# A change to a kernel

A Trainium2 kernel in raw Bass. Each change is traced through the code before it is run; then its result is given, and at the end why.

## The inputs

From the reference program:

~~~python
D_MODEL = 1024
BATCH = 1
SEQ = 256
DEPTH = 1
CHUNK = 64
EPS = 1e-6
RWKV_HEAD = 64
RWKV_HEADS = 8
RWKV_WIDTH = RWKV_HEADS * RWKV_HEAD
DECAY_LORA = 64
ICLR_LORA = 64
GATE_LORA = 128
GN_EPS = 64e-5
MLSTM_HEADS = 4
MLSTM_DK = 64
MLSTM_DV = 128
MLSTM_QK = MLSTM_HEADS * MLSTM_DK
MLSTM_WIDTH = MLSTM_HEADS * MLSTM_DV
CONV_WIDTH = 4
GATE_SOFTCAP = 15.0
MIX_WIDTH = RWKV_WIDTH + MLSTM_WIDTH
RWKV_COLS = 3 * RWKV_WIDTH + DECAY_LORA + ICLR_LORA + GATE_LORA
MLSTM_COLS = 2 * MLSTM_QK + 2 * MLSTM_WIDTH + 2 * MLSTM_HEADS
IN_COLS = RWKV_COLS + MLSTM_COLS
N_GROUPS = 4
EXPERTS_PER_GROUP = 8
N_EXPERTS = N_GROUPS * EXPERTS_PER_GROUP
TOP_K = 2
D_EXPERT = 256
DEPTH_2 = 2
N_EVEN = (DEPTH_2 + 1) // 2
N_ODD = DEPTH_2 // 2
GLA_HEADS = 4
GLA_DK = 64
GLA_DV = 128
GLA_RANK = 16
GLA_TAU = 16.0
GLA_CHUNK = 64
GLA_QK = GLA_HEADS * GLA_DK
GLA_V = GLA_HEADS * GLA_DV
SWA_HEADS = 8
SWA_KV_HEADS = 2
SWA_HEAD_DIM = 64
SWA_GROUP = SWA_HEADS // SWA_KV_HEADS
WINDOW = 128
def setup_inputs(seed=0):
    out = dict(first_inputs(seed))
    for name, value in second_inputs(seed + 1).items():
        if name != "x":
            out[name + "_2"] = value
    return out
def setup_inputs(seed=0):
    import zlib
    import numpy as np
    out = dict(_drawn_inputs(seed))
    spreads = {}
    factors = {'ada_b': 4.535,
     'mix_norm_w': 8.0,
     'rwkv_w_up': 25.304,
     'rwkv_k_k': 200.0,
     'rwkv_k_a': 4.478,
     'rwkv_gn_w': 64.0,
     'rwkv_gn_b': 200.0,
     'mlstm_conv_b': 200.0,
     'mlstm_i_b': 64.0,
     'mlstm_hn_w': 64.0,
     'ffn_norm_w': 34.528,
     'moe_b_group': 64.0,
     'moe_b_router': 64.0,
     'final_norm_w': 2.718,
     'gla_b_gate_2': 8.0,
     'gla_norm_w_2': 23.933,
     'attn_sinks_2': 200.0,
     'rwkv_w0': 8.0,
     'mlstm_conv_w': 8.0,
     'mlstm_f_b': 8.0,
     'ada_b_2': 2.956,
     'rel_bias_2': 20.594,
     'pool_scale_2': 5.947}
    for name, (base, spread) in spreads.items():
        noise = np.random.default_rng([zlib.crc32(name.encode()), seed]).standard_normal(out[name].shape)
        drawn = base * np.exp(spread * noise) if base else spread * noise
        out[name] = __import__('jax').numpy.asarray(drawn.astype(out[name].dtype))
    for name, factor in factors.items():
        out[name] = (out[name] * factor).astype(out[name].dtype)
    return out
~~~

## The kernel

This version passes the check below. Parts that the changes do not touch are left out, as marked.

~~~python
from contextlib import ExitStack
import concourse.bass as bass
from concourse import mybir
F32 = mybir.dt.float32
BF16 = mybir.dt.bfloat16
F32R = mybir.dt.float32r
I32 = mybir.dt.int32
ALU = mybir.AluOpType
ACT = mybir.ActivationFunctionType
AX_X = mybir.AxisListType.X
P = 128
D = 1024
SEQ = 256
TT = SEQ // P
KT = D // P
CH = 64
# ... lines 17 to 24 left out
SLOT = 2048
RING = 8
# ... lines 27 to 50 left out
SWA_H = 8
N_BUCKETS, MAX_DIST, WINDOW = 32, 128, 128
BIG = -1e30
STEP = {
# ... lines 55 to 89 left out
    "z.o1": 10,
    "z.o0": 7,
# ... lines 92 to 94 left out
    "l1.sd1": 8,
    "l1.sd0": 4,
    "l0.sd1": 8,
    "l0.sd0": 4,
    "q.sd1": 8,
    "q.sd0": 4,
    "c.ident": 7, "c.zeros": 22, "n.rstd0": 1, "n.rstd1": 2, "c.masks": 49, "m.rs": 1, "r.zero": 9, "r.rkp": 5, "r.kh": 6, "r.kend": 7,   "y.free": 2, "y.const": 12,   "f.rstd0": 1,
    "bn.rstd0": 1, "f.rstd1": 2, "bn.rstd1": 2, "bp.zero": 4, "bp.len": 10, "bg.rs": 1,
      "c.sig": 1, "n.sq0": 1, "n.sq1": 2, "n.row0": 3, "n.row1": 4, "n.a": 8, "w.col7": 1, "w.col8": 2,
    "m.lf": 4, "w.col9": 3, "m.sig": 5, "w.col10": 4, "w.col11": 5, "m.exp": 7, "w.col12": 6, "w.col0": 7,
    "w.col1": 8, "w.col2": 9, "w.col3": 10, "w.col4": 11, "w.col5": 12, "w.col6": 13,
# ... lines 106 to 112 stand in the diff
    48, "m.s": 50,  "r.sq": 2,    "r.pend": 13, "r.bh": 14,
    "r.bend": 15, "r.q": 18, "r.bon": 19, "i.done": 56, "y.sub0": 3, "y.var0": 6, "y.done0": 10, "y.sub1": 13,
    "y.var1": 16, "y.done1": 20, "o.gate": 1, "o.x0": 5, "q.ss0": 1, "q.xn0": 2, "o.x1": 9, "q.ss1": 3,
# ... lines 116 to 122 stand in the diff
    "l1.ss1": 3, "l1.xn1": 4, "l1.mod": 4, "l1.vh": 6, "l1.v": 8, "l1.x0": 12, "z.ss0": 2,
# ... lines 124 to 130 stand in the diff
        self.eng, self.sem, self.n = eng, sem, n
    def link(self, ins):
        self.n += 1
        ins.then_inc(self.sem, 1)
        self.eng.wait_ge(self.sem, self.n)
    def mark(self, ins):
        self.n += 1
        ins.then_inc(self.sem, 1)
    def at(self, name):
        assert STEP[name] == self.n, (name, self.n)
def program(nc, A, out):
    ctx = ExitStack()
    with ctx:
        def sb(name, shape, dt=F32):
            return ctx.enter_context(nc.sbuf_tensor(name, shape, dt))
        def sem(name):
            return ctx.enter_context(nc.semaphore(name))
        ps = ctx.enter_context(nc.psum_tensor("ps", [P, 8, 512], F32))
# ... lines 149 to 156 left out
        hT, hT_lo = sb_twice("hT", [P, KT, SEQ])
        ring, ring_lo = sb_twice("ring", [P, RING, SLOT])
# ... lines 159 to 163 left out
        def area(kb, words):
            return arena[:, int(kb * KB):int(kb * KB) + words]
# ... lines 166 to 180 left out
        state = area(58, 2048).rearrange("p (c i v) -> p c i v", c=4, i=4)
# ... lines 182 to 189 left out
        ident = sb("ident", [P, P])
        ones = sb("ones", [P, P])
# ... lines 192 to 223 left out
        v = {s: sem("v_" + s) for s in "c n w m r i s p y o q e f bn bp bg bs bo l0 pn pp l1 z".split()}
        a = {s: sem("a_" + s) for s in "c n w m r i s o q e f bn bp bg bs bo l0 pn l1 z".split()}
        g = {s: sem("g_" + s) for s in "c n m r y q f bn bp bg pp".split()}
        t = {s: sem("t_" + s) for s in "n w m r i o q e bn bg bs bo l0 pn pp l1".split()}
        ring_in = [sem(f"ring_in{i}") for i in range(RING)]
        x_in, c_in, prm_in, col_in, par_in, gate_in, row_in = (
            sem(n) for n in ("x_in", "c_in", "prm_in", "col_in", "par_in", "gate_in", "row_in"))
        ada_done = sem("ada_done")
        t_win = sem("t_win")
        s_out = sem("s_out")
        wout_in = sem("wout_in")
        t_ada, t_as, t_u, t_ds, t_y, t_out = (sem(n) for n in ("t_ada", "t_as", "t_u", "t_ds", "t_y", "t_out"))
# ... lines 236 to 310 left out
        svt = area(16, 256).rearrange("p (a n) -> p a n", a=TT)
        glr_t = arena[0:16, 17 * KB:18 * KB]
        swm = area(18, 64)
# ... lines 314 to 316 left out
        at = area(54, 1024).rearrange("p (a h t) -> p a h t", a=TT, h=4)
# ... lines 318 to 322 left out
        gsq = area(78, 1024).rearrange("p (a n) -> p a n", a=TT)
        sc = area(40, 8 * 384).rearrange("p (h k) -> p h k", h=8)
        p_t = area(52, 24 * P).rearrange("p (j q) -> p j q", j=24)
        bias8 = area(83, 8 * 256).rearrange("p (h k) -> p h k", h=8)
        hots = arena[0:64, 30 * KB:30 * KB + 384]
# ... lines 328 to 333 stand in the diff
        short = area(36.5, 64).rearrange("p (g t) -> p g t", g=4)
        pcnt, pcnti = area(56, 16), area(56.5, 16).bitcast(mybir.dt.int32)
        mod3_acc = [wup[:, :, :].rearrange("p j n -> p (j n)"), gate2[0][:, :], gate2[3][:, :]]
        mod1_slot = [macc[:, 1, :], macc[:, 0, :], gate1[:, 0, :], gate1[:, 1, :]]
        mod1_acc = [macc[:, 2, :], wup[:, :, :].rearrange("p j n -> p (j n)"), area(8, D)]
# ... lines 339 to 346 left out
        gT_hi = gate1_r[:, :, :].rearrange("p v n -> p (v n)").rearrange("p (k t) -> p k t", k=KT)
# ... lines 348 to 350 left out
        over_in = [sem(f"over_in{i}") for i in range(3)]
        third_in = [sem(f"third_in{i}") for i in range(2)]
        ada2_in = [sem(f"ada2_in{i}") for i in range(2)]
        rt_in, par2_in, bias_out, bias_in, nrm_in, pool_in = (
            sem(n) for n in ("rt_in", "par2_in", "bias_out", "bias_in", "nrm_in", "pool_in"))
        t_gv, a_gv, t_gather, t_gu, t_turn, t_dn, t_scatter, t_fin, a_hg, a_silu, a_y, v_sel, v_act, v_hg, v_turn, v_ye, v_ada2, v_fin = (
            sem(n) for n in ("t_gv", "a_gv", "t_gather", "t_gu", "t_turn", "t_dn", "t_scatter", "t_fin", "a_hg", "a_silu", "a_y", "v_sel", "v_act",
# ... lines 358 to 364 stand in the diff
            sem(n) for n in ("t_up", "t_ft", "t_fd", "a_fact", "a_ft", "v_fact_t", "a_w1", "v_w1", "a_w2", "v_w2"))
        t_bias, a_bias, a_hi, v_lo = (
            sem(n) for n in ("t_bias", "a_bias", "a_hi", "v_lo"))
        mod3_in = [sem(f"mod3_in{i}") for i in range(2)]
        scratch_d = nc.dram_tensor("bias_rows", (SWA_H, P * 384), F32, kind="Internal").ap()
        in2_cols = [0, 256, 512, 768, 1024, 1280, 1552, 1808, 2064]
        stream2 = [("in", c0) for c0 in in2_cols] + [("out", q) for q in range(4)]
        ones2 = arena[0:4, 86 * KB:87 * KB]
        def scratch(i):
            return ring[:, tmp_slot[i], 0:1024].rearrange("p (g h s) -> p g h s", g=4, h=4)
# ... lines 375 to 377 left out
        def to_end():
            return pend[:, :, :].unsqueeze(3).to_broadcast([P, 4, NC, CH])
# ... lines 380 to 428 left out
        out_hi = [mlp_hi[i] for i in (5, 6, 0, 1)]
# ... lines 430 to 444 left out
        def loaded(eng, key):
            eng.wait_ge(ring_in[place[key] % RING], 16 * (place[key] // RING + 1))
# ... lines 447 to 452 left out
        def g_rstd(pool, c, st, tt):
            pool.wait_ge(v[st], STEP[f"{st}.ss{tt}"])
# ... lines 455 to 473 left out
        def a_norm(act, st, shift, scale, after=None, between=None, meanwhile=None, out=hT, hi=None, bank=0):
# ... lines 475 to 483 left out
        def a_norm_out(act, c, st, shift, scale, meanwhile=None, out=hT, hi=None, bank=0):
# ... lines 485 to 487 left out
            for k in (2, 3, 6, 7):
                act.wait_ge(t[st], k // 2 + 1)
                c.link(nc.scalar.activation(out[:, k, :], ps[:, bank + k // 2, 256 * (k % 2):256 * (k % 2) + 256], ACT.Identity,
                                            bias=shift[:, k:k + 1], scale=scale[:, k:k + 1]))
# ... lines 492 to 555 left out
        def mm3(o, x_hi, x_lo, w_hi, w_lo, start=False, stop=False):
            for i, (l, r) in enumerate(((x_hi, w_hi), (x_hi, w_lo), (x_lo, w_hi))):
                ins = nc.tensor.matmul(o, l, r, start=start and i == 0, stop=stop and i == 2, skip_group_check=True)
            return ins
        def trailing(eng, lo, x, hi):
            return eng.tensor_tensor(lo, x, hi.bitcast(F32), ALU.subtract)
        def t_norm(pe, st, after=None, between=None, bank=0):
# ... lines 563 to 593 left out
        def main_half_in(sp, i, half, blocks=range(QE)):
# ... lines 595 to 626 left out
        def half_landed(pe, i, half, r):
# ... lines 628 to 631 left out
            elif HOME_OF[n] < 2:
                c = 2 * HOME_OF[n] + r
                pe.wait_ge(moe_in[c], len(range(c, len(stream), RING)) * 16 + 16 * (FILLS[n] + 1))
            else:
                pe.wait_ge(third_in[r], 16 * QE * (FILLS[n] + 1))
        def down_landed(pe, i, f):
# ... lines 638 to 640 left out
            else:
                c = 4 + f
                pe.wait_ge(moe_in[c], len(range(c, len(stream), RING)) * 16 + 16 * (n + 1))
# ... lines 644 to 667 left out
        def sp_tail(sp):
            gv_chunk(sp, 12)
            sp.wait_ge(bias_out, 16)
            sp.dma_start(scratch_d.rearrange("h (q l) -> h q l", q=P)[:, 1:P, :],
                         scratch_d[:, 0:384].unsqueeze(1).to_broadcast([SWA_H, P - 1, 384])).then_inc(bias_out, 16)
# ... lines 673 to 695 left out
            sp.dma_start(sink_b, A["attn_sinks_2"].to_broadcast([P, SWA_H])).then_inc(par2_in, 16)
# ... lines 697 to 710 left out
            for m in range(3):
                bias = A["ada_b_2"][m // 2, m % 2:m % 2 + 1, 2 * D:3 * D]
                sp.dma_start(gate2[m][:, :], bias.to_broadcast([P, D])).then_inc(par2_in, 16)
# ... lines 714 to 730 left out
        def sp_block2(sp):
            for i, (kind, c0) in enumerate(stream2):
                if i >= RING:
                    first = 0 if i == RING else 4 * (i - RING) + 4
                    for n in range(first, min(4 * (i - RING) + 8, 24)):
                        mod1_in(sp, n)
                    sp.wait_ge(t_bin, i - RING + 1)
                elif i == 0:
                    sp.wait_ge(t_gu, 2 * NI - 2)
                elif i == 4:
                    sp.wait_ge(t_dn, 2 * NI)
                if i == RING:
                    sp.wait_ge(t_dn, 2 * NI)
                    sp.wait_ge(bias_out, 32)
                    sp.dma_start(bias8[:, :, :], scratch_d[:, 127:127 + P * 383].rearrange("h (q l) -> q h l", l=383)[:, :, 0:256]
                                 ).then_inc(bias_in, 16)
                if kind == "in":
# ... lines 748 to 757 stand in the diff
            first_chunks_in(sp, 0, (0, 5, 6, 7))
            sp.wait_ge(t_bout, 4)
            first_chunks_in(sp, 0, (1, 2, 3, 4))
            sp_mlp(sp, 0)
            sp.wait_ge(t_up, 14)
# ... lines 763 to 771 left out
            sp.wait_ge(v["pp"], STEP["pp.x1"])
# ... lines 773 to 804 left out
        def _(sp):
# ... lines 806 to 808 left out
            for i, (kind, n) in enumerate(stream):
                if i >= RING:
                    k0, n0 = stream[i - RING]
# ... lines 812 to 816 left out
                if kind == "ada":
                    vec, q = n // 4, n % 4
                    src = A["ada_w"][0].rearrange("(p t) n -> p t n", t=8)[:, 2 * q:2 * q + 2, vec * D:(vec + 1) * D]
                    sp.dma_start(dst.rearrange("p (t n) -> p t n", t=2), src).then_inc(ring_in[i % RING], 16)
                else:
                    src = A["w_in"][0].rearrange("(p t) n -> p t n", t=8)[:, :, 256 * n:256 * n + 256]
                    sp.dma_start(dst.rearrange("p (t n) -> p t n", t=8), src).then_inc(ring_in[i % RING], 16)
# ... lines 824 to 844 left out
        def _(pool):
# ... lines 846 to 895 left out
            pool.dma_start(wup[0:64, 0, :], A["rwkv_w_up"][0]).then_inc(lora_in, 16)
            pool.dma_start(wup[64:128, 1, :], A["rwkv_a_up"][0]).then_inc(lora_in, 16)
            pool.dma_start(gup[:, :], A["rwkv_g_up"][0]).then_inc(lora_in, 16)
# ... lines 899 to 933 left out
            pool.wait_ge(v["m"], STEP["m.ss"])
# ... lines 935 to 1002 left out
            for tt in range(TT):
                pool.wait_ge(v["f"], STEP[f"f.ss{tt}"])
# ... lines 1005 to 1020 left out
            pool.wait_ge(v["bg"], STEP["bg.ss"])
# ... lines 1022 to 1037 left out
            pool.wait_ge(v["bo"], STEP["bo.len"])
# ... lines 1039 to 1041 left out
            pool.wait_ge(v["bo"], STEP["bo.x1"])
# ... lines 1043 to 1046 left out
        def a_mlp_loop(act, layer):
# ... lines 1048 to 1055 left out
            def chunk(m, j, first=False, last=False):
# ... lines 1057 to 1061 left out
                for r in range(2):
                    s_ = 4 * (j % 2) + 2 + r
                    act.wait_ge(mlp_in[s_], ring2_n[s_] + 64 * layer + 16 * (m + j // 2) + 16)
                    nc.scalar.copy(mlp_hi[s_], ring[:, s_, :]).then_inc(a_w2, 1)
# ... lines 1066 to 1079 left out
        def a_w1_hi(act, layer, m, j, parts=(0, 1)):
            for r in parts:
                s_ = 4 * (j % 2) + r
                act.wait_ge(mlp_in[s_], ring2_n[s_] + 64 * layer + 16 * (m + j // 2) + 16)
                nc.scalar.copy(mlp_hi[s_], ring[:, s_, :]).then_inc(a_w1, 1)
        def a_hT_hi(act, st, hi, half):
            act.wait_ge(v[st], STEP[st + (".vh", ".v")[half]])
            k = 4 * half
            nc.scalar.copy(hi[:, k:k + 4, :], hT[:, k:k + 4, :]).then_inc(a_hi, 1)
        def v_hT_lo(dve, st, hi, n):
            for i, k in enumerate((0, 4)):
                dve.wait_ge(a_hi, 2 * n + i + 1)
                trailing(nc.vector, hT_lo[:, k:k + 4, :], hT[:, k:k + 4, :], hi[:, k:k + 4, :]).then_inc(v_lo, 1)
        def v_w1_lo(dve, layer, m, j, parts=(0, 1)):
            for r in parts:
                s_ = 4 * (j % 2) + r
                dve.wait_ge(a_w1, 16 * layer + 4 * m + 2 * j + r + 1)
                trailing(nc.vector, ring_lo[:, s_, :], ring[:, s_, :], mlp_hi[s_]).then_inc(v_w1, 1)
        def a_squares_t(act, layer, m, j, tt):
            act.wait_ge(t_ft, 16 * layer + 4 * m + 2 * j + tt + 1)
            nc.scalar.copy(fact_hi[:, tt], ps[:, 6 + tt, :].rearrange("p (f n) -> p f n", f=4)).then_inc(a_ft, 1)
# ... lines 1101 to 1104 left out
        def v_w2_lo(dve, layer, m, j):
            for r in range(2):
                s_ = 4 * (j % 2) + 2 + r
                dve.wait_ge(a_w2, 16 * layer + 4 * m + 2 * j + r + 1)
                trailing(nc.vector, ring_lo[:, s_, :], ring[:, s_, :], mlp_hi[s_]).then_inc(v_w2, 1)
# ... lines 1110 to 1163 left out
        def t_mlp_loop(pe, layer):
            def up(m, j, tt, first=False):
# ... lines 1166 to 1168 left out
                for k in range(KT):
# ... lines 1170 to 1173 left out
                    tok, cols = slice(P * tt, P * tt + P), slice(512 * (k % 4), 512 * (k % 4) + 512)
# ... lines 1175 to 1184 left out
            def down_part(j, tt, f, h):
                s0 = 4 * (j % 2) + 2
                cols = slice(D * (f % 2) + 512 * h, D * (f % 2) + 512 * h + 512)
# ... lines 1188 to 1235 left out
        def t_zero(pe):
            for j in range(4):
                for q in range(4):
                    ins = nc.tensor.matmul(ps[:, j, P * q:P * q + P], zeros_b, zeros_b, start=True, stop=True,
                                           skip_group_check=True)
            return ins
        @block.scalar
        def _(act):
# ... lines 1244 to 1288 left out
            nc.scalar.copy(ebc, ps[0:SWA_H, 4, 0:384]).then_inc(a_bias, 1)
# ... lines 1290 to 1304 left out
            def a_row(j):
                act.wait_ge(t_gv, 4 * j + 4)
                nc.scalar.copy(gv_row[j], ps[:, gv_bank[j], :]).then_inc(a_gv, 1)
# ... lines 1308 to 1360 left out
            def group_root(tt):
                s8 = small[:, 32 + 8 * tt:40 + 8 * tt]
                act.wait_ge(v["y"], STEP[f"y.var{tt}"])
                nc.scalar.activation(s8, s8, ACT.Sqrt).then_inc(a_gn, 1)
# ... lines 1365 to 1367 left out
            for tt in range(TT):
                if tt:
                    group_root(1)
                tok = slice(P * tt, P * tt + P)
# ... lines 1372 to 1390 left out
            def gathered(p, part):
                act.wait_ge(t_gather, 4 * p + 2 * part + 1)
                for i in range(2):
                    k = 4 * part + i
                    ins = nc.scalar.activation(hT[:, k, :], ps[:, 6, 256 * i:256 * i + 256], ACT.Identity,
                                               bias=mod_c[:, 2, k:k + 1], scale=mod_c[:, 3, k:k + 1])
# ... lines 1397 to 1426 left out
            def copied(i):
                act.wait_ge(t_bin, i + 1)
# ... lines 1429 to 1449 left out
            for i in range(2):
                c.link(nc.scalar.activation(zb[:, i, :], ps[:, 1, 256 * i:256 * i + 256], ACT.Identity, bias=prm_c[:, 54 + i:55 + i]))
            c.at("bg.zb")
            c.link(nc.scalar.activation(az[:, :, :], zb[:, :, :], ACT.Abs))
            c.link(nc.scalar.activation(az[:, :, :], az[:, :, :], ACT.Exp, scale=-1.0))
            c.link(nc.scalar.activation(az[:, :, :], az[:, :, :], ACT.Ln, bias=ones[:, 0:1]))
# ... lines 1456 to 1458 left out
            c.link(nc.scalar.activation(eb[:, :, :], nb2[:, :, :], ACT.Exp, scale=-1.0 / 16))
            c.link(nc.scalar.activation(enb[:, :, :], nb2[:, :, :], ACT.Exp, scale=1.0 / 16))
# ... lines 1461 to 1463 left out
            c.link(nc.scalar.copy(ktz[0:64, 0::2, :], kg[0:64, :, :]))
            c.link(nc.scalar.copy(ktz[64:128, 1::2, :], kg[64:128, :, :]))
            c.at("bg.pad")
            copied(3)
            act.wait_ge(t["bg"], STEP["bg.tr"])
            c.link(nc.scalar.copy(ket[:, :, :], ps[:, 0, :].rearrange("p (a n) -> p a n", a=2)))
            c.at("bg.ket")
# ... lines 1471 to 1476 stand in the diff
                if i == 6:
                    act.wait_ge(t_fin, FIN[1, 2])
                copied(i)
                if i == 6:
                    act.wait_ge(t["bg"], STEP["bg.o"])
                    out_hi_copy(0)
                    act.wait_ge(v["bg"], STEP["bg.ss"])
                    out_hi_copy(1)
                elif i == 7:
                    act.wait_ge(v["bg"], STEP["bg.y"])
                    out_hi_copy(2)
            cp.at("bp.a")
            nc.scalar.activation(swm[:, 48:49], ones[:, 0:1], ACT.Exp)
            def exp_part(part):
                act.wait_ge(v["bs"], STEP[f"bs.sub{part}"])
                for i in range(8 if part == 0 else 4):
# ... lines 1493 to 1502 stand in the diff
                act.wait_ge(t["bo"], k // 2 + 1)
                ch.link(nc.scalar.copy(gT_hi[:, k:k + 2, :], ps[:, k // 2, :].rearrange("p (k t) -> p k t", k=2)))
            for k in (0, 2):
                out_t(k)
            exp_part(0)
            exp_part(1)
            for j in (0, 1):
                weights_t(j)
            c.at("bs.pt0")
# ... lines 1512 to 1524 stand in the diff
                act.wait_ge(done, n)
                a_w1_hi(act, layer, 0, 0, (0,))
            a_norm(act, "l0", *mod_of[1], after="bo", between=lambda: w1_first(0, t_bout, 4), hi=gT_hi)
            a_w1_hi(act, 0, 0, 0, (1,))
            a_mlp_loop(act, 0)
            c = Counter(act, a["pn"])
            act.wait_ge(t["pn"], STEP["pn.row"])
            c.link(nc.scalar.copy(row3, ps[:, 4, :]))
            c.at("pn.row")
            a_root(act, c, "pn", 0, "l0")
            def pooled(tt):
                for k in range(4):
                    act.wait_ge(t["pn"], STEP["pn.row"] + 2 * tt + 1)
                    c.link(nc.scalar.activation(hT[:, k, P * tt:P * tt + P], ps[:, 4 + 2 * tt, P * k:P * k + P], ACT.Identity,
                                                bias=mod_of[2][0][:, k:k + 1], scale=mod_of[2][1][:, k:k + 1]))
                c.at(f"pn.h{tt}")
            a_root_first(act, c, "pn", 1, "l0")
            a_root_second(act, c, "pn", 1, "l0")
# ... lines 1543 to 1551 left out
            act.wait_ge(v["l1"], STEP["l1.x1"] - 2)
# ... lines 1553 to 1557 left out
            act.wait_ge(v["l1"], STEP["l1.x1"])
# ... lines 1559 to 1565 left out
        def _(dve):
# ... lines 1567 to 1641 left out
            dve.wait_ge(t["m"], STEP["m.bc"])
# ... lines 1643 to 1656 left out
            for h in range(4):
                dve.wait_ge(t["m"], STEP[f"m.sc{h // 2}"])
# ... lines 1659 to 1665 left out
            den, rec = small[:, 16:24], small[:, 24:32]
# ... lines 1667 to 1693 left out
            nc.vector.tensor_copy(c2_b, ccol[:, 8:16].unsqueeze(2).to_broadcast([P, 8, 32])).then_inc(v_fin, 1)
# ... lines 1695 to 1751 left out
            dve.wait_ge(a["r"], STEP["r.tok"])
# ... lines 1753 to 1958 left out
            for i in range(NI):
# ... lines 1960 to 1975 left out
                nc.vector.tensor_reduce(w_slot[:, i % 2:i % 2 + 1], turned[:, 256:512], AX_X, ALU.add).then_inc(v_turn, 1)
                nc.vector.tensor_scalar(owns, turned[:, 256:512], 0.0, None, ALU.not_equal).then_inc(v_turn, 1)
                for h in range(2):
                    dve.wait_ge(a_y, 2 * i + h + 1)
                    cols = slice(512 * h, 512 * h + 512)
                    nc.vector.scalar_tensor_tensor(y_lo[:, cols], ps[:, 6 + h, :], w_slot[:, i % 2:i % 2 + 1],
                                                   y_hi[:, cols].bitcast(F32), ALU.mult, ALU.subtract).then_inc(v_ye, 1)
# ... lines 1983 to 2101 left out
            for q in range(3):
                dve.wait_ge(a["bs"], STEP[f"bs.hi{q}"])
# ... lines 2104 to 2106 left out
            mx, es, dn = swm[:, 0:16], swm[:, 16:32], swm[:, 32:48]
# ... lines 2108 to 2117 left out
            for j in range(6):
                dve.wait_ge(t["bs"], STEP["bs.s0"] + j)
                if j < 2:
                    c.link(nc.vector.scalar_tensor_tensor(sc[:, 4 * j:4 * j + 4, 0:P], ps[:, bs_bank[j], :].rearrange("p (h k) -> p h k", h=4),
                                                          0.125, bias8[:, 4 * j:4 * j + 4, P:2 * P], ALU.mult, ALU.add))
                else:
                    hs = slice(2 * (j - 2), 2 * (j - 2) + 2)
                    c.link(nc.vector.scalar_tensor_tensor(sc[:, hs, P:3 * P], ps[:, bs_bank[j], :].rearrange("p (h k) -> p h k", h=2),
                                                          0.125, bias8[:, hs, :], ALU.mult, ALU.add))
                if j % 2:
                    under_maximum(*parts[j // 2])
                    c.at(f"bs.sub{j // 2}")
            def out_lo(cb, k):
                dve.wait_ge(a["bo"], k // 2 + 1)
                cb.link(trailing(nc.vector, hT_lo[:, k:k + 2, :], ps[:, k // 2, :].rearrange("p (k t) -> p k t", k=2),
                                 gT_hi[:, k:k + 2, :]))
            cb = Counter(dve, v["bo"])
# ... lines 2135 to 2156 stand in the diff
            c.at("bo.len")
            v_residual_norm(dve, c, "bo", gate2[0][:, :], 4, lambda j: dve.wait_ge(t_bout, j + 1), "l0", *mod_of[1],
                            mod=lambda _: v_w1_lo(dve, 0, 0, 0, (0,)), together=True)
            v_hT_lo(dve, "l0", gT_hi, 0)
            v_w1_lo(dve, 0, 0, 0, (1,))
# ... lines 2162 to 2164 left out
            cp = Counter(dve, v["pp"])
            dve.wait_ge(pool_in, 32)
            cp.link(nc.vector.tensor_tensor(gate2[2][:, :], gate2[2][:, :], psc_b, ALU.mult))
            cp.at("pp.g2")
            v_w1_lo(dve, 1, 0, 0, (1,))
            c, cn, ready = Counter(dve, v["l0"], STEP["l0.v"]), Counter(dve, v["pn"]), halves_down(dve, 0)
            v_residual(dve, c, "l0", gate2[1][:, :], 0, 0, ready)
# ... lines 2172 to 2193 left out
            v_residual_norm(dve, cp, "pp", gate2[2][:, :], 0, lambda j: dve.wait_ge(t["pp"], j + 1), "l1", *mod_of[3],
# ... lines 2195 to 2217 left out
        def _(pe):
            pe.wait_ge(g["c"], STEP["c.ident"])
            def mod_rows(vec):
                for q in range(4):
                    loaded(pe, ("ada", 4 * vec + q))
                    w = slot(("ada", 4 * vec + q)).rearrange("p (t m k) -> p t k m", t=2, k=KT)
                    for r in range(2):
                        for h in range(2):
                            quad = slice(64 * r + 32 * h, 64 * r + 32 * h + 32)
                            ins = nc.tensor.matmul(ps[quad, 4 + vec, :].rearrange("p (k m) -> p k m", k=4), c1_b[:, 2 * q + r, :],
                                                   w[:, r, 4 * h:4 * h + 4, :], start=q == 0, stop=q == 3,
                                                   skip_group_check=True)
# ... lines 2230 to 2284 left out
            nc.tensor.matmul(ps[0:SWA_H, 4, 0:384], rel_sb[0:33, :], hots[0:33, :], start=True, stop=True).then_inc(t_bias, 1)
# ... lines 2286 to 2306 left out
            pe.wait_ge(v["m"], STEP["m.pt"])
# ... lines 2308 to 2320 left out
            pe.wait_ge(v["m"], STEP["m.ss"])
# ... lines 2322 to 2327 left out
            def gv(n):
                vec, q = n // 4, n % 4
                pe.wait_ge(gv_in[n % 4], gv_base[n % 4] + 16 * (n // 4 + 1))
                for r in range(2):
                    for h in range(2):
                        quad = slice(64 * r + 32 * h, 64 * r + 32 * h + 32)
                        ins = nc.tensor.matmul(ps[quad, gv_bank[vec], :], c2_b[:, 2 * q + r, :],
                                               gv_home[n][:, D * r + 512 * h:D * r + 512 * h + 512], start=q == 0, stop=q == 3,
                                               skip_group_check=True)
# ... lines 2337 to 2351 left out
            pe.wait_ge(lora_in, 16 * 3)
# ... lines 2353 to 2406 left out
            def whole(step, gi, lhs, rhs):
                tok = slice(P * (gi // 2), P * (gi // 2) + P)
# ... lines 2409 to 2412 left out
            def block(step, kind, lhs, rhs, gi, ch, hh):
                tt, h = gi // 2, 4 * (gi % 2) + hh
                rows = slice(CH * ch, CH * ch + CH)
                tok = slice(P * tt + CH * ch, P * tt + CH * ch + CH)
# ... lines 2417 to 2426 left out
            for step, (kind, lhs, rhs, need_a, need_v, free) in enumerate(INV_T):
                if step == 1:
                    pe.wait_ge(a["r"], STEP["r.tok"])
# ... lines 2430 to 2450 left out
            def mixer_out(tt, parts):
                for i in parts:
                    cols = slice(P * i, P * i + P)
# ... lines 2454 to 2473 left out
            for ch in range(NC):
# ... lines 2475 to 2489 left out
                if ch < NC - 1:
                    pe.wait_ge(a["s"], ch + 1)
                    for i in range(4):
                        cols = slice(P * i, P * i + P)
# ... lines 2494 to 2536 left out
            for k in range(KT):
                rows = slice(64 * (k % 2), 64 * (k % 2) + 36)
                ins = nc.tensor.matmul(ps[rows, 7, 0:256], w_rt[:, k, :], hT[:, k, :], start=k < 2, stop=k >= KT - 2,
                                       skip_group_check=True)
# ... lines 2541 to 2609 left out
            def down(i):
# ... lines 2611 to 2617 left out
                for f in range(2):
                    down_landed(pe, i, f)
                    for h in range(2):
                        for j in range(QE):
                            rows = slice(CAPQ * j, CAPQ * j + CAPQ)
                            ins = nc.tensor.matmul(ps[rows, 6 + h, :], tb[:, P * f + CAPQ * j:P * f + CAPQ * j + CAPQ],
                                                   down_row(i, j)[:, D * f + 512 * h:D * f + 512 * h + 512], start=f == 0, stop=f == 1,
                                                   skip_group_check=True)
                    ins.then_inc(t_dn, 1)
            def scatter(i):
# ... lines 2628 to 2631 left out
                for part, y in enumerate((y_hi, y_lo)):
                    if part:
                        pe.wait_ge(v_ye, 2 * i + 2)
                    for tt in range(TT):
                        for h in range(2):
                            ins = nc.tensor.matmul(ps[:, 2 * tt + h, :], owns[:, P * tt:P * tt + P], y[:, 512 * h:512 * h + 512],
                                                   start=i == 0 and part == 0, stop=i == NI - 1 and part == 1,
                                                   skip_group_check=True)
# ... lines 2640 to 2684 left out
            def projection(i):
                pe.wait_ge(ring2[i % RING], 16 * (i // RING + 1))
# ... lines 2687 to 2704 left out
                ins.then_inc(t_bin, 1)
# ... lines 2706 to 2723 left out
            for tt in range(TT):
                tok = slice(P * tt, P * tt + P)
# ... lines 2726 to 2749 left out
            pe.wait_ge(v["bg"], STEP["bg.state"])
# ... lines 2751 to 2765 left out
            c = Counter(pe, t["bs"])
            pe.wait_ge(a["bp"], STEP["bp.a"])
            for j in range(6):
# ... lines 2769 to 2772 left out
                for i, h in enumerate(hs):
                    q = slice(0, P) if j < 2 else slice(P, 2 * P)
                    ins = nc.tensor.matmul(ps[:, bs_bank[j], n * i:n * i + n], sq_t[:, h // 2, q], kz[:, h // 4, h % 2, 0:n],
                                           start=True, stop=True)
                c.mark(ins)
                if j == 0:
                    c.at("bs.s0")
            cb = Counter(pe, t["bo"])
            def out_transposes(k0):
                for k in range(k0, k0 + 4):
                    for tt in range(TT):
                        o = (k % 2) * 256 + tt * P
# ... lines 2785 to 2804 stand in the diff
                    n = 4 * j + i
# ... lines 2806 to 2832 stand in the diff
            pe.wait_ge(a["pn"], STEP["pn.row"])
            pe.wait_ge(g["pp"], STEP["pp.band"])
            pe.wait_ge(v["pn"], STEP["pn.xn0"])
            for k in range(KT):
                o = P * (k % 4)
                ins = nc.tensor.matmul(ps[:, 4 + k // 4, o:o + P], xn[:, 0, P * k:P * k + P], band0[:, k // 2, 0, :],
                                       start=True, stop=True)
                if k % 4 == 3:
                    c.mark(ins)
            for k in range(KT):
                o = P * (k % 4)
                nc.tensor.matmul(ps[:, 6 + k // 4, o:o + P], xn[:, 0, P * k:P * k + P], band0[:, k // 2, 1, :],
                                 start=k % 4 == 0, stop=False, skip_group_check=True)
            pe.wait_ge(v["pn"], STEP["pn.xn1"])
            for k in range(KT):
                o = P * (k % 4)
                ins = nc.tensor.matmul(ps[:, 6 + k // 4, o:o + P], xn[:, 1, P * k:P * k + P], band1[:, k // 2, :],
                                       start=False, stop=True, skip_group_check=True)
# ... lines 2851 to 2865 left out
            pe.wait_ge(v["pp"], STEP["pp.x0"])
# ... lines 2867 to 2891 left out
def kernel(**inputs):
# ... lines 2893 to 2897 left out
    arrays, A = {}, {}
    for name in _INS + ["hots"]:
        a = distance_buckets() if name == "hots" else _np.ascontiguousarray(inputs[name])
        arrays[f"in_{name}_dram"] = a
        A[name] = nc.dram_tensor(f"in_{name}_dram", a.shape, _mybir.dt.from_np(a.dtype), kind="ExternalInput").ap()
# ... lines 2903 to 2906 left out
~~~

## The check

Each version is built for the chip and then run in the instruction-level simulator with its race detector on. The run must end, and the outputs must be finite and agree with the reference within bounds. A version can fail by a data race, a semaphore race, a deadlock, NaN or inf, wrong values, a read of memory that it has not written, or a refusal by the build. The simulator fills memory that was never written with NaN and refuses most reads of bytes that still belong to an earlier tile.

## Change 1, to the kernel above

~~~diff
--- before.py
+++ after.py
@@ -106,7 +106,7 @@
          "i.a": 40, "o.hT0": 4, "o.hT1": 8,
       "q.a": 12, "e.lgt": 1, "e.expg": 2, "e.expd": 3, "f.sq0": 1, "bn.sq0": 1, "f.sq1": 2, "bn.sq1":
     2, "bn.a": 6, "bg.glr": 1, "bg.zb": 3, "bg.ln": 6, "bg.exp": 8, "bg.pad": 10, "bg.ket": 11, "bp.a": 13,
-    "bs.hi0": 1, "bs.hi1": 2, "bs.hi2": 3, "bs.exp0": 11, "bs.exp1": 15, "bs.pt0": 17, "bs.exp2": 21, "bs.es": 22, "bs.pt": 26, "bs.hi3": 27, "bo.hT": 4,
+    "bs.hi0": 1, "bs.hi1": 2, "bs.hi2": 3, "bs.exp0": 11, "bs.exp1": 15, "bs.pt0": 17, "bs.exp2": 21, "bs.es": 22, "bs.pt": 26, "bs.bc": 28, "bs.hi3": 29, "bo.hT": 4,
       "l0.a": 12,
     "l1.a": 12,   "n.ss0": 1, "n.ss1": 2, "n.xn0": 3, "n.xn1": 4, "n.mod": 7, "n.vh": 9,
     "n.v": 11, "w.prmc": 1, "w.gb": 2, "w.pre": 2, "m.conv": 16, "m.rows": 23, "m.z": 32, "m.pt": 38, "m.ss":
@@ -116,7 +116,7 @@
     "q.xn1": 4, "q.mod": 4, "q.vh": 6, "q.v": 8, "e.lgt": 1, "e.g": 4, "e.d": 22, "e.cw": 31, "e.mk": 32, "e.pick": 52, "e.rk": 56, "f.mod": 2, "f.x0": 6,
     "f.w0": 7, "f.ss0": 8, "f.x1": 13, "f.w1": 14, "f.ss1": 15, "f.n1": 18, "bn.ss0": 1, "bn.xn0": 2, "f.own1": 23, "bn.ss1": 3,
     "bn.xn1": 4, "bn.mod": 4, "bn.vh": 6, "bn.v": 8, "bg.scan": 4, "bg.kt": 6, "bg.kend": 8, "bg.at": 10,
-    "bg.state": 22, "bg.ss": 26, "bg.y": 31, "bg.lo": 34, "bs.sub0": 6, "bs.sub1": 11, "bs.sub2": 16, "bs.den": 20, "bs.y": 23, "bo.lo":
+    "bg.state": 22, "bg.ss": 26, "bg.y": 31, "bg.lo": 34, "bs.sub0": 6, "bs.sub1": 11, "bs.sub2": 16, "bs.den": 19, "bs.lo3": 20, "bs.y": 22, "bo.lo":
     4, "bo.len": 5, "bo.x0": 9, "l0.ss0": 1, "l0.xn0": 2, "bo.x1": 13, "l0.ss1": 3, "l0.xn1": 4, "l0.mod": 4,
     "l0.vh": 6, "l0.v": 8, "l0.x0": 12, "pn.ss0": 1, "pn.xn0": 2, "l0.x1": 16, "pn.ss1": 3, "pn.xn1": 4,
         "pp.x0": 5, "l1.ss0": 1, "l1.xn0": 2, "pp.x1": 9,
@@ -124,7 +124,7 @@
     "l1.x1": 16, "z.ss1": 4, "z.out1": 5, "n.t": 4, "w.prm": 1, "w.if": 2, "m.bc": 1, "m.sc0": 2, "m.sc1": 3,
     "m.num": 4,       "o.t": 8, "q.t": 4,
     "e.lgt": 1, "e.rt": 2, "e.rank": 3, "bn.t": 4, "bg.lr": 1, "bg.z": 2, "bg.at0": 3, "bg.tr": 5, "bg.ds": 6, "bg.o": 7, "bs.s0": 1,
-    "bs.tr0": 7, "bs.o0": 13, "bs.o": 14, "l0.t": 4,  "pp.mm": 4, "l1.t": 4,
+    "bs.tr0": 7, "bs.o0": 11, "bs.tr4": 12, "bs.b0": 14, "bs.o1": 16, "l0.t": 4,  "pp.mm": 4, "l1.t": 4,
 }
 class Counter:
     def __init__(self, eng, sem, n=0):
@@ -328,6 +328,8 @@
         rel_sb = arena[0:64, 32 * KB:32 * KB + 8]
         ebc = arena[0:SWA_H, 34 * KB:34 * KB + 384]
         y2 = macc[:, 0:2, :]
+        dn_b = area(8, 1024).rearrange("p (a j e n) -> p a j e n", a=TT, j=4, e=2)
+        one_over = area(40, 1024).rearrange("p (a n) -> p a n", a=TT)
         band0 = masks[:, :, :].rearrange("p (g x) t -> p g x t", x=2)
         band1 = early[:, 512:1024].rearrange("p (g t) -> p g t", g=4)
         row3 = area(16, 512)
@@ -358,7 +360,7 @@
                              "v_hg", "v_turn", "v_ye", "v_ada2", "v_fin"))
         ring2 = [sem(f"ring2_{i}") for i in range(RING)]
         t_half, a_gn = sem("t_half"), sem("a_gn")
-        t_bin, t_bout, lora_in = (sem(n) for n in ("t_bin", "t_bout", "lora_in"))
+        t_bin, t_bout, lora_in, out2_in = (sem(n) for n in ("t_bin", "t_bout", "lora_in", "out2_in"))
         mlp_in = ring2
         ring2_n = [16 * len(range(i, 13, RING)) for i in range(RING)]
         t_up, t_ft, t_fd, a_fact, a_ft, v_fact_t, a_w1, v_w1, a_w2, v_w2 = (
@@ -748,10 +750,16 @@
                     sp.dma_start(ring[:, i % RING, :].rearrange("p (t n) -> p t n", t=8),
                                  A["attn_w_in_2"][0].rearrange("(t p) n -> p t n", t=8)[:, :, c0:c0 + 256]
                                  ).then_inc(ring2[i % RING], 16)
-                else:
+                elif c0 < 2:
                     sp.dma_start(ring[:, i % RING, :].rearrange("p (t n) -> p t n", t=2),
                                  A["attn_w_out_2"][0].rearrange("(t p) n -> p t n", t=8)[:, 2 * c0:2 * c0 + 2, :]
                                  ).then_inc(ring2[i % RING], 16)
+                else:
+                    for kv in range(2):
+                        sp.dma_start(ring[64 * kv:64 * kv + 64, i % RING, :].rearrange("p (t n) -> p t n", t=2),
+                                     A["attn_w_out_2"][0].rearrange("(h p) n -> p h n", p=64)
+                                     [:, 8 + 4 * kv + 2 * (c0 - 2):10 + 4 * kv + 2 * (c0 - 2), :]
+                                     ).then_inc(out2_in if kv else ring2[i % RING], 16)
             sp.wait_ge(t_bin, 9)
             sp.wait_ge(g["bp"], STEP["bp.zero"])
             sp.dma_start(gate2[3][0:1, :], A["ada_b_2"][1, 1:2, 2 * D:3 * D]).then_inc(par2_in, 16)
@@ -1471,6 +1479,8 @@
             c = Counter(act, a["bs"])
             def out_hi_copy(q):
                 act.wait_ge(ring2[(9 + q) % RING], 32)
+                if q > 1:
+                    act.wait_ge(out2_in, 16 * (q - 1))
                 c.link(nc.scalar.copy(out_hi[q], ring[:, (9 + q) % RING, :]))
                 c.at(f"bs.hi{q}")
             for i in range(4, 9):
@@ -1493,10 +1503,10 @@
                     h = i + 4 * (part == 2)
                     s_ = sc[:, h, 0:P] if part == 0 else sc[:, h, P:3 * P]
                     m = i + (0, 8, 12)[part]
-                    c.mark(nc.scalar.activation(s_, s_, ACT.Exp, bias=swm[:, m:m + 1]))
+                    c.mark(nc.scalar.activation(s_, s_, ACT.Exp, bias=swm[:, m:m + 1], accum_out=swm[:, 32 + m:33 + m]))
                 c.at(f"bs.exp{part}")
             def weights_t(j):
-                act.wait_ge(t["bs"], STEP["bs.tr0"] + j)
+                act.wait_ge(t["bs"], STEP["bs.tr0"] + j if j < 4 else STEP["bs.tr4"] + j - 4)
                 c.link(nc.scalar.copy(p_t[:, 4 * j:4 * j + 4, :], ps[:, bs_bank[j], :].rearrange("p (j q) -> p j q", j=4)))
             ch = Counter(act, a["bo"])
             def out_t(k):
@@ -1512,13 +1522,18 @@
             exp_part(2)
             c.link(nc.scalar.activation(swm[:, 16:32], swm[:, 16:32], ACT.Exp))
             c.at("bs.es")
-            nc.scalar.activation(swm[:, 49:50], ones[:, 0:1], ACT.Sqrt)
             for j in range(2, 6):
                 weights_t(j)
             c.at("bs.pt")
+            for tt in range(TT):
+                act.wait_ge(t["bs"], STEP["bs.b0"] + tt)
+                c.link(nc.scalar.copy(one_over[:, tt, :], ps[:, tt, :]))
+            c.at("bs.bc")
+            nc.scalar.activation(swm[:, 49:50], ones[:, 0:1], ACT.Sqrt)
             out_hi_copy(3)
-            for k in (4, 6):
-                out_t(k)
+            for tt in range(TT):
+                act.wait_ge(v["bs"], STEP["bs.y"] - 1 + tt)
+                ch.link(nc.scalar.copy(gT_hi[:, 4:8, P * tt:P * tt + P], y2[:, tt, 512:1024].rearrange("p (k t) -> p k t", k=4)))
             c = ch
             c.at("bo.hT")
             def w1_first(layer, done, n):
@@ -2135,22 +2150,23 @@
             for k in (0, 2):
                 out_lo(cb, k)
             dve.wait_ge(a["bs"], STEP["bs.es"])
-            for o, s_ in ((0, sc[:, :, 0:P]), (8, sc[:, :, P:3 * P])):
-                c.link(nc.vector.tensor_reduce(dn[:, o:o + 8], s_, AX_X, ALU.add))
             c.link(nc.vector.tensor_tensor(dn, dn, es, ALU.add))
             c.link(nc.vector.reciprocal(dn, dn))
+            c.link(nc.vector.tensor_copy(dn_b, dn.rearrange("p (a e j) -> p a j e", a=TT, e=2).unsqueeze(4)
+                                         .to_broadcast([P, TT, 4, 2, 64])))
             c.at("bs.den")
             dve.wait_ge(a["bs"], STEP["bs.hi3"])
             c.link(trailing(nc.vector, ring_lo[:, 12 % RING, :], ring[:, 12 % RING, :], out_hi[3]))
+            c.at("bs.lo3")
             for tt in range(TT):
-                dve.wait_ge(t["bs"], STEP["bs.o0"] + tt)
-                c.link(nc.vector.tensor_tensor(y2[:, tt, 512:1024].rearrange("p (h n) -> p h n", h=8),
-                                               ps[:, 2 + tt, :].rearrange("p (h n) -> p h n", h=8),
-                                               dn[:, 8 * tt:8 * tt + 8].unsqueeze(2).to_broadcast([P, 8, 64]), ALU.mult))
+                y_t = y2[:, tt, 512:1024]
+                dve.wait_ge(t["bs"], STEP[f"bs.o{tt}"])
+                c.link(nc.vector.tensor_tensor(y_t, ps[:, 2 + tt, :], one_over[:, tt, :], ALU.mult))
+                dve.wait_ge(a["bo"], 3 + tt)
+                tok = slice(P * tt, P * tt + P)
+                cb.link(trailing(nc.vector, hT_lo[:, 4:8, tok], y_t.rearrange("p (k t) -> p k t", k=4), gT_hi[:, 4:8, tok]))
             c.at("bs.y")
             c = cb
-            for k in (4, 6):
-                out_lo(c, k)
             c.at("bo.lo")
             dve.wait_ge(g["bp"], STEP["bp.len"])
             c.link(nc.vector.reciprocal(short[:, :, :], short[:, :, :]))
@@ -2785,20 +2801,17 @@
                         ins = nc.tensor.transpose(ps[:, k // 2, o:o + P], y2[:, tt, P * k:P * k + P], ident[:, :])
                     if k % 2:
                         cb.mark(ins)
-            def out_products(k0):
-                for j in range(4):
-                    for k in range(k0, k0 + 4):
-                        if j == 0 and k % 2 == 0:
-                            pe.wait_ge(v["bo"], k // 2 + 1)
-                        cols = slice(D * (k % 2) + 512 * (j % 2), D * (k % 2) + 512 * (j % 2) + 512)
-                        tok = slice(P * (j // 2), P * (j // 2) + P)
-                        ins = mm3(ps[:, 4 + j, :], gT_hi[:, k, tok], hT_lo[:, k, tok], out_hi[k // 2][:, cols],
-                                  ring_lo[:, (9 + k // 2) % RING, cols], start=k == 0, stop=k == KT - 1)
-                    if k0:
-                        ins.then_inc(t_bout, 1)
-            pe.wait_ge(v["bg"], STEP["bg.y"])
-            out_transposes(0)
-            for j in range(6):
+            def out_products(k0, j):
+                for k in range(k0, k0 + 4):
+                    if j == 0 and k0 == 0 and k % 2 == 0:
+                        pe.wait_ge(v["bo"], k // 2 + 1)
+                    cols = slice(D * (k % 2) + 512 * (j % 2), D * (k % 2) + 512 * (j % 2) + 512)
+                    tok = slice(P * (j // 2), P * (j // 2) + P)
+                    ins = mm3(ps[:, 4 + j, :], gT_hi[:, k, tok], hT_lo[:, k, tok], out_hi[k // 2][:, cols],
+                              ring_lo[:, (9 + k // 2) % RING, cols], start=k == 0, stop=k == KT - 1)
+                if k0:
+                    ins.then_inc(t_bout, 1)
+            def weights_transposes(j):
                 if j % 2 == 0:
                     pe.wait_ge(a["bs"], STEP[f"bs.exp{j // 2}"])
                 for i in range(4):
@@ -2806,27 +2819,49 @@
                     h, o = (n, 0) if n < 8 else ((n - 8) // 2, P + P * (n % 2))
                     ins = nc.tensor.transpose(ps[:, bs_bank[j], P * i:P * i + P], sc[:, h, o:o + P], ident[:, :])
                 c.mark(ins)
-                if j == 0:
-                    c.at("bs.tr0")
+            def weighted_values(tt):
+                for kv in range(2):
+                    for r in range(1 + tt):
+                        weights = p_t[:, 8 + 8 * kv + r:16 + 8 * kv:2, :] if tt else p_t[:, 4 * kv:4 * kv + 4, :]
+                        ins = nc.tensor.matmul(ps[64 * kv:64 * kv + 64, 2 + tt, :].rearrange("p (j q) -> p j q", j=4),
+                                               svt[:, r, 64 * kv:64 * kv + 64], weights, start=r == 0, stop=r == tt,
+                                               skip_group_check=True)
+                c.mark(ins)
+            pe.wait_ge(v["bg"], STEP["bg.y"])
+            out_transposes(0)
+            weights_transposes(0)
+            c.at("bs.tr0")
+            for j in range(1, 4):
+                weights_transposes(j)
             pe.wait_ge(a["bs"], STEP["bs.pt0"])
-            for h in range(SWA_H):
-                kv = slice(64 * (h // 4), 64 * (h // 4) + 64)
-                ins = nc.tensor.matmul(ps[:, 2, 64 * h:64 * h + 64], p_t[:, h, :], svt[:, 0, kv], start=True, stop=True)
-            c.mark(ins)
+            weighted_values(0)
             c.at("bs.o0")
+            weights_transposes(4)
+            c.at("bs.tr4")
+            weights_transposes(5)
+            pe.wait_ge(v["bs"], STEP["bs.den"])
+            pe.wait_ge(v["bo"], 2)
+            for tt in range(TT):
+                for j in range(4):
+                    ins = nc.tensor.matmul(ps[:, tt, P * j:P * j + P], dn_b[:, tt, j].rearrange("p e n -> p (e n)"), ident[:, :],
+                                           start=True, stop=True)
+                c.mark(ins)
+                if tt == 0:
+                    c.at("bs.b0")
+            pe.wait_ge(v["bg"], STEP["bg.lo"])
+            for j in range(2):
+                pe.wait_ge(a["bs"], STEP["bs.es"] + 1 + j)
+                out_products(0, j)
             pe.wait_ge(a["bs"], STEP["bs.pt"])
-            for h in range(SWA_H):
-                kv = slice(64 * (h // 4), 64 * (h // 4) + 64)
-                for r in range(2):
-                    ins = nc.tensor.matmul(ps[:, 3, 64 * h:64 * h + 64], p_t[:, 8 + 2 * h + r, :], svt[:, r, kv],
-                                           start=r == 0, stop=r == 1)
-            c.mark(ins)
-            c.at("bs.o")
-            pe.wait_ge(v["bg"], STEP["bg.lo"])
-            out_products(0)
-            pe.wait_ge(v["bs"], STEP["bs.y"])
-            out_transposes(4)
-            out_products(4)
+            weighted_values(1)
+            c.at("bs.o1")
+            for j in range(2, 4):
+                out_products(0, j)
+            pe.wait_ge(v["bs"], STEP["bs.lo3"])
+            for tt in range(TT):
+                pe.wait_ge(v["bo"], 3 + tt)
+                for j in (2 * tt, 2 * tt + 1):
+                    out_products(4, j)
             t_norm(pe, "l0")
             t_mlp_loop(pe, 0)
             c = Counter(pe, t["pn"], STEP["pn.row"])
~~~

### Trace

1. The hunks in order.
- STEP: a["bs"] gains bc 28, and hi3 becomes 29.
- STEP: v["bs"] becomes den 19, lo3 20, y 22.
- STEP: t["bs"] becomes tr0 7, o0 11, tr4 12, b0 14, o1 16.
- New views: `dn_b` = area(8,1024), `one_over` = area(40,1024).
- New semaphore `out2_in`.
- SP: output weight chunks 2 and 3 (ring slots 3 and 4) each load as two 64-partition DMAs, one on `ring2`, one on `out2_in`.
- ACT: an `out2_in` wait, `accum_out` on the exps, a new index in `weights_t`, copies of banks 0 and 1 into `one_over`, and `gT_hi[:, 4:8]` taken from y2.
- DVE: reduces removed, `dn_b` copy added, y computed transposed, `hT_lo` written per token tile.
- PE: transposes, weighted values, broadcast products and output products reordered; banks 0 to 7.

2. Counters.
- ACT reaches 26 at pt; two copies give 28 and hi3 gives 29.
- DVE starts at 16: add 17, reciprocal 18, copy 19, trailing 20, y at 21 and 22.
- PE leaves the scores at 6: transposes 0 to 3 give 7 to 10, values 11, transposes 4 and 5 give 12 and 13, broadcasts 14 and 15, values 16.
- `weights_t` waits for 7, 8, 9, 10, 12, 13, which match.
- The ACT and DVE bo counters reach 4.
All the printed `at` assertions hold.

3. Do the accumulator columns match the old reduces? Part 0 has m = 0..7 with h = 0..7. Part 1 has m = 8..11 with h = 0..3. Part 2 has m = 12..15 with h = 4..7. Column 32+m is therefore dn[8*tt+h], over the same 128 or 256 columns as before. DVE adds `es` after a["bs"] ≥ 22, which needs every exp mark. Each dn column has its writer.

4. Layout. `weighted_values` puts head 4*kv+j, feature d at partition 64*kv+d, column block j.
- For tt = 1, kv = 1, r = 1 the slice 17:24:2 gives 17, 19, 21, 23, which equals 8+2h+r for h = 4..7.
- `dn_b` splits dn as (a e j), so h = 4e+j. The product with ident gives out[m, q] = dn_b[q, m], the reciprocal for partition m and query q.
- The weights load takes heads 8+4*kv+2*(c0-2) and the next one. For c0 = 2 these are 8, 9 and 12, 13, matching k-tiles 4 and 5. For c0 = 3 they are 10, 11 and 14, 15.
The permutations agree with one another.

5. PSUM.
- Broadcasts overwrite banks 0 and 1 after `pe.wait_ge(v["bo"], 2)`. DVE reaches 2 only after its own reads and after a["bo"] ≥ 2, so both readers are done.
- kv = 0 and kv = 1 write partitions 0-63 and 64-127. The Trainium skill's PSUM page says a `first_mm` clears only the quadrants written, so kv = 1 does not disturb kv = 0.
- `out_products(0, 0)` into bank 4 waits for 23 (`weights_t(2)` done), and j = 1 into bank 5 waits for 24. `bs_bank` is left out; the waits fit banks 2 to 5 in order for transposes 0 to 3.
- Each output bank opens at k = 0 and stops at k = 7, with nothing else starting in that bank in between.

6. Does `one_over` overwrite live scores? Its 1024 words cover sc heads 0, 1 and part of 2. ACT writes after t["bs"] ≥ 14, while the last transpose of sc is 13. The DVE reduces are gone. DVE reads `one_over` after `dve.wait_ge(a["bs"], STEP["bs.hi3"])`, 29, beyond bc 28. That wait closes it.

7. Does `dn_b` overwrite `mod1_acc[2]`, also area(8, D)? The consumers of `mod1_acc` are left out, so the overlap cannot be decided. The mod1 slots include macc 0 and 1, reused as y2 before this point, so the loading at least is over by then.

8. Removed waits.
- The second transposes of y2 are replaced by ACT's wait for v["bs"] ≥ 21 and 22, which are the two y writes.
- DVE waits for a["bo"] ≥ 3 and 4 before each trailing.
- PE waits for v["bo"] ≥ 3 and 4 before `out_products(4, ·)`, and for v["bs"] ≥ 20 for slot 4's low part.
- t_bout rises in bank order 4 to 7, as the residual expects.
Every operand of the late products is gated.

9. Is there a cycle? ACT's bc needs PE 14 and 15, which need DVE 19, which needs ACT 22 only. PE's later waits for ACT 23, 24 and 26 need transposes 9 to 13, already issued. DVE's hi3 wait needs ACT's bc, then the chunk 3 load. There is no cycle.

10. The loads. At i = 11, the kv = 1 half of chunk 2 does `.then_inc(out2_in if kv else ring2[i % RING], 16)`. At i = 12, the kv = 1 half of chunk 3 increments the same `out2_in`. ACT waits with `act.wait_ge(out2_in, 16 * (q - 1))`: 16 for q = 2, 32 for q = 3. Can chunk 3's DMA be in flight while the wait for 16 is open?

11. Between the two issues SP runs `mod1_in` for n = 20..23 and `sp.wait_ge(t_bin, 5)`. No printed line waits for `out2_in` there. The body of `mod1_in` is left out, but its slots include macc 0 and 1, the home of y2. ACT's q = 2 copy comes only after v["bg"] ≥ bg.y, when y2 has been written. SP has thus passed those mod1 loads and can issue chunk 3 before ACT reaches its wait. No printed line gives an order from the q = 2 wait back to the i = 12 issue.

12. Does queue order close it? The DMA page of the Trainium skill says completion is not FIFO per issuing engine. It also says that two DMAs in flight on one semaphore let a wait for the first pass on early engine completions of the second. So `out2_in ≥ 16` could be met by a mixture, with part of partitions 64-127 of slot 3 not landed, unless another wait has already covered chunk 2. The `ring2[3]` wait for 32 covers only the kv = 0 half, a separate DMA.

13. The wait for 32 at q = 3 is the full total and is sound. `lora_in` at 16*3 and `pool_in` at 32 are totals too. The per-slot `ring2` semaphores do not mix chunks. Of the two `out2_in` waits, only the wait for 16 is below the total.

14. Weighing. Counts, layout, banks and cycles all close. The area(8) overlap stays undecided behind omitted lines. The remaining doubt is the shared `out2_in`: two unordered DMAs increment it and an intermediate wait takes 16. The forecast is a semaphore race at the q = 2 wait. The doubt is whether the detector treats DMAs issued by one engine as ordered.

Verdict before the run: it fails with a semaphore race (chance of passing: 27 in 100).

### Result

The version passed the check.

## Why change 1 passed

A near version failed with a data race:

~~~text
RaceCondition: Single-core race (core 0)
READ(ring) without proper synchronization with prior op WRITE(ring) that updates ring2_4 to 64, but this READ only waited on ring2_4 >= 48. The prior op is SDMA packets on HWDGE queue of SP (qSPDynamicHW) engines 0,1,2,3,4,5,6,7,8,9,10,11,12,13,14,15 (#210 on engine 0).
Prior Instruction I-399 :  SP DMACopy out=[dt.float32@ring_set+8192:[[16384, 128], [512, 4], [1, 512]]] in=[dt.float32@in_mlp_w1_2_dram_set+512:[[4096, 128], [524288, 4], [1, 512]]] queue=qSPDynamicHW mode=Copy oob_is_err=True cce_op=AluOpType.bypass single_packet=False ant_dge_precooked=True  update:S[ring2_4]+=16
[cut]
~~~

From that version to this one:

~~~diff
--- before.py
+++ after.py
@@ -361,5 +361,5 @@
         ring2 = [sem(f"ring2_{i}") for i in range(RING)]
         t_half, a_gn = sem("t_half"), sem("a_gn")
-        t_bin, t_bout, lora_in = (sem(n) for n in ("t_bin", "t_bout", "lora_in"))
+        t_bin, t_bout, lora_in, out2_in = (sem(n) for n in ("t_bin", "t_bout", "lora_in", "out2_in"))
         mlp_in = ring2
         ring2_n = [16 * len(range(i, 13, RING)) for i in range(RING)]
@@ -760,5 +760,5 @@
                                      A["attn_w_out_2"][0].rearrange("(h p) n -> p h n", p=64)
                                      [:, 8 + 4 * kv + 2 * (c0 - 2):10 + 4 * kv + 2 * (c0 - 2), :]
-                                     ).then_inc(ring2[i % RING], 16)
+                                     ).then_inc(out2_in if kv else ring2[i % RING], 16)
             sp.wait_ge(t_bin, 9)
             sp.wait_ge(g["bp"], STEP["bp.zero"])
@@ -1479,5 +1479,7 @@
             c = Counter(act, a["bs"])
             def out_hi_copy(q):
-                act.wait_ge(ring2[(9 + q) % RING], 32 if q < 2 else 48)
+                act.wait_ge(ring2[(9 + q) % RING], 32)
+                if q > 1:
+                    act.wait_ge(out2_in, 16 * (q - 1))
                 c.link(nc.scalar.copy(out_hi[q], ring[:, (9 + q) % RING, :]))
                 c.at(f"bs.hi{q}")
~~~

The easiest place to break was the semaphore count on ring slots 3 and 4. Output chunks 2 and 3 now load as two DMAs each, while every later reader counts fills through `ring2_n[i] = 16 * len(range(i, 13, RING))`, which is 32 for slots 3 and 4: one fill at i = 3 or 4, one at i = 11 or 12.

`.then_inc(out2_in if kv else ring2[i % RING], 16)` keeps that base at 32. The first MLP fill then takes `ring2[4]` to 48, which `ring2_n[s_] + 64 * layer + 16 * (m + j // 2) + 16` demands at layer 0, m = 0, j = 1.

The near version put both halves on `ring2`. Slot 4 stood at 16 + 32 = 48 before the MLP load I-399, which raised it to 64, and the reader still waited for 48: the message's two numbers. The reader is not named; `a_w1_hi` with s_ = 4 is likely. `ring2[3]` had the same offset in the w2 copy. The deciding rule comes from the code and the message: a wait must count every increment of its semaphore up to and including the fill it relies on.

`out_hi_copy` reads all 128 partitions after `ring2` at 32 plus `out2_in` at 16 or 32.

The trace in hindsight. Steps 12 to 14 turned a page hazard into the forecast. The two kv = 1 DMAs share `out2_in`, and `act.wait_ge(out2_in, 16 * (q - 1))` waits for 16 at q = 2. It was assumed that nothing ahead of this wait shows chunk 2's kv = 1 half landed; the run raised nothing there. The DMA page does warn that two in-flight DMAs on one semaphore can meet the first wait early. No printed line orders that wait before chunk 3's issue; the chip was not run.

Step 13 passed over the count that mattered. It said the `ring2` semaphores do not mix chunks, yet never carried their totals into the MLP waits built on `ring2_n`. Computing 32 for slots 3 and 4, then 48 for the first MLP fill, would have shown why a separate `out2_in` exists and that the later readers stay right.

To carry over. When one load on a reused ring slot is split into several DMAs, recount that slot's semaphore through every later wait computed from a fill count. Treat a semaphore shared by two such DMAs as a separate question, which the DMA page answers with one semaphore per in-flight slot.
